# A change to a kernel

A Trainium2 kernel in raw Bass. Each change is traced through the code before it is run; then its result is given, and at the end why.

## The inputs

From the reference program:

~~~python
D_MODEL = 1024
BATCH = 1
SEQ = 512
DEPTH = 2
DEC_BATCH = 8
DEC_SEQ = 1
PAST_LEN = 1024
PAGE_SIZE = 128
N_MIXERS = 2
N_GLA_LAYERS = (DEPTH + 1) // 2
N_NSA_LAYERS = DEPTH // 2
D_FF = 4 * D_MODEL
EPS = 1e-6
GLA_HEADS = 4
GLA_DK_TOT = D_MODEL // 2
GLA_DV_TOT = D_MODEL
GLA_DK = GLA_DK_TOT // GLA_HEADS
GLA_DV = GLA_DV_TOT // GLA_HEADS
GLA_GATE_RANK = 16
GLA_TAU = 16.0
GLA_CHUNK = 64
GLA_IN = 2 * GLA_DK_TOT + 2 * GLA_DV_TOT + GLA_GATE_RANK
NSA_HEADS = 16
NSA_KV_HEADS = 4
NSA_GROUP = NSA_HEADS // NSA_KV_HEADS
HEAD_DIM = D_MODEL // NSA_HEADS
NSA_QD = NSA_HEADS * HEAD_DIM
NSA_KVD = NSA_KV_HEADS * HEAD_DIM
NSA_IN = NSA_QD + 6 * NSA_KVD + 3 * NSA_HEADS
L_CMP = 32
CMP_STRIDE = 16
CMP_HIDDEN = 4 * HEAD_DIM
L_SLC = 64
SLC_RATIO = L_SLC // CMP_STRIDE
N_SEL = 16
WINDOW = 512
NSA_QBLOCK = 64
ROT_DIM = HEAD_DIM // 4
ROPE_THETA = 500000.0
kernel_name = 'gla_nsa_hybrid_step'
~~~

The reference program's inputs, by name, type and shape:

~~~text
x_prompt: float32 [1, 512, 1024]
x_sample: float32 [8, 1, 1024]
state_gla: float32 [1, 8, 4, 128, 256]
cache_k_cmp: float32 [1, 80, 128, 4, 64]
cache_v_cmp: float32 [1, 80, 128, 4, 64]
cache_k_slc: float32 [1, 80, 128, 4, 64]
cache_v_slc: float32 [1, 80, 128, 4, 64]
cache_k_win: float32 [1, 8, 512, 4, 64]
cache_v_win: float32 [1, 8, 512, 4, 64]
page_table: int32 [8, 8]
norm_mix: float32 [2, 1024]
norm_mlp: float32 [2, 1024]
mlp_up: float32 [2, 1024, 4096]
mlp_down: float32 [2, 4096, 1024]
gla_w_in: float32 [1, 1024, 3088]
gla_w_gate2: float32 [1, 16, 512]
gla_b_gate: float32 [1, 512]
gla_g_out: float32 [1, 256]
gla_w_out: float32 [1, 1024, 1024]
nsa_w_in: float32 [1, 1024, 2608]
nsa_b_gate: float32 [1, 48]
nsa_g_q: float32 [1, 64]
nsa_g_k: float32 [1, 3, 64]
nsa_g_kcmp: float32 [1, 64]
nsa_cmp_pe: float32 [1, 2, 32, 64]
nsa_cmp_w1: float32 [1, 2, 32, 64, 256]
nsa_cmp_b1: float32 [1, 2, 256]
nsa_cmp_w2: float32 [1, 2, 256, 64]
nsa_w_out: float32 [1, 1024, 1024]
~~~

## The kernel

This version passes the check below. Parts that the changes do not touch are left out, as marked.

~~~python
import numpy as np
import concourse.bass as bass
from concourse import mybir
from contextlib import ExitStack
F32 = mybir.dt.float32
F32R = mybir.dt.float32r
BF16 = mybir.dt.bfloat16
I32 = mybir.dt.int32
ALU = mybir.AluOpType
ACT = mybir.ActivationFunctionType
AX = mybir.AxisListType
D = 1024
NP = 512
NS = 8
T = NP + NS
# ... lines 16 to 19 left out
TT = NP // 128
# ... lines 21 to 27 left out
HD = 64
KV, GQ = 4, 4
PAST = 1024
PAGE = 128
WIN = 512
CS = 16
NB = PAST // CS - 1
# ... lines 35 to 38 left out
HH = PAST // CS
RT = WIN // HH
# ... lines 41 to 50 left out
def _constant_columns():
    at = 0
# ... lines 53 to 60 left out
def _parameter_columns():
    at = 0
# ... lines 63 to 68 left out
def trunk(nc, ins, outs):
    ctx = ExitStack()
    with ctx:
        TOTAL = 53208
        N_BASE = -(-(N_CONST + N_PARAM + 2 * T + 1 + 64 + 256) // 8) * 8
        blocks, first = [], 0
        for name, n in (("residual", DC * T), ("normed_x", DC * T), ("weights", 2 * 4096), ("base", N_BASE),
                        ("phase", TOTAL - 2 * DC * T - 2 * 4096 - N_BASE)):
            blocks.append((first, ctx.enter_context(nc.sbuf_tensor(name, [128, n], F32))))
            first += n
        phase = blocks[-1][0]
        mem_base = nc.sbuf_base - 4 * TOTAL
        at = {}
        used = [0]
        def columns_of(start, n):
            first, tensor = [b for b in blocks if b[0] <= start][-1]
            return tensor[:, start - first:start - first + n]
# ... lines 86 to 90 left out
        def cols(name, start, n):
            return columns_of(at[name][0] + start, n)
# ... lines 93 to 97 left out
        rstd = carve("rstd", T)
        rstd2 = carve("rstd2", T)
        eps_col = carve("eps_col", 1)
        identb = carve("identb", 64).bitcast(BF16)
        zerosb = carve("zerosb", 256).bitcast(BF16)
        used[0] = phase
        def C(name):
            a, n = CONSTS[name]
            return const[:, a:a + n]
# ... lines 107 to 161 left out
        nq = carve("nq", DC * T).rearrange("p (c t) -> p c t", t=T)
        nk = carve("nk", 4 * T).rearrange("p (c t) -> p c t", t=T)
        kvt = carve("kvt", 5 * 12 * 128).rearrange("p (t n) -> p t n", t=5)
        gates = carve("gates", 5 * 48).rearrange("p (t n) -> p t n", t=5)
        gs = carve("gs", 3)
        kc = carve("kc", 2 * 9 * (NB + 2)).rearrange("p (c b n) -> p c b n", c=2, b=9)
# ... lines 168 to 175 left out
        vc = carve("vc", 9 * 256).rearrange("p (b n) -> p b n", b=9)
        lq = carve("lq", 2 * 1024 + 128)
# ... lines 178 to 181 left out
        def W(start, n):
            assert start + n <= 7504
            return columns_of(wk + start, n)
# ... lines 185 to 200 left out
        pst = W(0, PST * 1024).rearrange("p (s a n) -> p s a n", s=PST, a=2)
        pcs = W(5120, 2 * GQ * CW).rearrange("p (e g n) -> p e g n", e=2, g=GQ)
        pct = W(5376, 2 * 256).rearrange("p (s e q) -> p s e q", s=2, e=2)
        small = W(6640, 64)
        ptt = [kvt[:, 0:TT, start:start + 256].rearrange("p k (a q) -> p k a q", a=2) for start in (0, 256, 512, 1024)]
        kcz = kc[:, :, 8, 0:2 * CW]
        vcz = columns_of(at["rstd"][0], 2 * 2 * GQ * HD).rearrange("p (h g d) -> p h g d", h=KV, g=GQ)
        qs = part("qs", at["lq"][0], 2, 2, GQ, 128)
        ks_high = [part(f"ks_high{e}", at["ring"][0] + 2048 * e, 2, 2, 512) for e in range(2)]
# ... lines 210 to 216 stand in the diff
        scm = W(5888, NB)
        pad = W(5960, 4 * NBLK + 1)
        pair = W(6030, 4 * NBLK)
        pslc = W(6100, NBLK)
        eq = W(6120, NBLK - 3)
        drop = W(6140, NBLK - 3)
# ... lines 223 to 232 stand in the diff
                     for j, (name, offset) in enumerate((("lq", 0), ("lq", 1024), ("vc", 0), ("vc", 1024)))]
        slot = [ctx.enter_context(nc.psum_tensor(f"slot{s}", [128, 2, 512], F32)) for s in range(4)]
        OUT_BANK, CMP_BANK = 4, 5
        slot += [slot[3][:, 0:1, :], slot[3][:, 1:2, :]]
        def sem(name):
            return ctx.enter_context(nc.semaphore(name))
# ... lines 239 to 244 left out
        x_in = [sem(f"x_in{half}") for half in range(2)]
# ... lines 246 to 307 left out
        gates_saved = sem("gates_saved")
        gs_in = sem("gs_in")
# ... lines 310 to 323 left out
        vcz_lq_zero = sem("vcz_lq_zero")
# ... lines 325 to 337 left out
        pv_done = sem("pv_done")
        srows_first = sem("srows_first")
        kt_used = sem("kt_used")
# ... lines 341 to 344 left out
        o_rows_ready = sem("o_rows_ready")
# ... lines 346 to 348 left out
        srows_used = sem("srows_used")
        wrows_used = sem("wrows_used")
        kt_ready = sem("kt_ready")
# ... lines 352 to 430 left out
        for what, r, sp in compression_steps():
# ... lines 432 to 439 left out
        UNITS = DC * 2 * TT
# ... lines 441 to 470 left out
                return ps[:, 0, 0:2 * w].rearrange("p (a n) -> p a n", a=2)
            return ps[:, :, 0:w]
# ... lines 473 to 479 stand in the diff
            product(("d_pt", m), 2 + (m + 1) % 2)
        product("d_o", 0)
# ... lines 482 to 509 left out
            return ap.rearrange("p (a n) -> p a n", a=2)
        X_READ, X_GLA = DC, 2 * DC
# ... lines 512 to 518 stand in the diff
                    b = min(first + n - o, 8 * m + 8)
# ... lines 520 to 527 stand in the diff
            assert CONSTS["ident"] == (0, 128)
            sp.dma_start(const[:, 0:128], ins["const"][:, 0:128]).then_inc(ident_in, 16)
            sp.dma_start(xins, ins["x_sample"].rearrange("b o n -> b (o n)")).then_inc(ident_in, 16)
            for half in range(2):
                n = slice(512 * half, 512 * half + 512)
                sp.dma_start(xin[:, :, n], ins["x_prompt"][:, :, n].rearrange("o (t p) n -> p (o t) n", p=128))\
                    .then_inc(x_in[half], 16)
# ... lines 535 to 581 left out
            for kv in range(2):
                if kv == 0:
                    sp.wait_ge(tile_used[1], (TILE_NSA_OUT - 1) // 2)
                else:
                    sp.wait_ge(w1_rest_ready, 8)
# ... lines 587 to 595 stand in the diff
            sp.wait_ge(no_ready, GROUPS)
            for m in range(8):
                if m >= 2:
                    sp.wait_ge(wrows_used, m - 1)
# ... lines 600 to 605 left out
        def _(pool):
            chain = [0]
            def link(ins_):
                chain[0] += 1
                ins_.then_inc(pool_chain, 1)
                pool.wait_ge(pool_chain, chain[0])
            nc.gpsimd.memset(eps_col, EPS).then_inc(bf_ready, 1)
            nc.gpsimd.memset(cols("zerosb", 0, 256), 0.0).then_inc(bf_ready, 1)
            def decay_keys(h):
                pool.wait_ge(dif_exp, h + 1)
                pool.wait_ge(gz_ready, 2 * GH)
                for s in range(NSUB):
                    w = SUB * (s + 1)
                    part = kp2[:, h % 2, KOFF[s]:KOFF[s + 1]].rearrange("p (c j) -> p c j", c=TT)
                    keys = gk[:, h, 0:NP].rearrange("p (c j) -> p c j", c=TT)[:, :, 0:w]
# ... lines 621 to 676 left out
            def rows_load(r):
# ... lines 678 to 680 left out
                else:
                    src = outs[4 + 2 * kv].rearrange("l o (n s) k d -> (l o n) (s k d)", s=CS)
                    pool.dma_start(rows16[r % 2][0:NP // CS, :], src).then_inc(rows_in[r % 2], 16)
# ... lines 684 to 698 left out
            for what, n in steps():
                if what == "z" and n + 2 < len(chunks):
                    projection_rest(n + 2)
                elif what == "sw":
                    pool.wait_ge(full[where(("sw", n))[0]], where(("sw", n))[1] + 1)
                    nc.gpsimd.tensor_tensor(z4[:, n % 4, :], z4[:, n % 4, :], C("cos"), ALU.mult).then_inc(cos_ready, 1)
# ... lines 705 to 709 left out
            for r in range(10):
# ... lines 711 to 722 left out
                if r == 7:
                    pool.wait_ge(kc_ready, 5)
                    pool.wait_ge(bias_ready, 2)
                    nc.gpsimd.memset(vcz, 0.0).then_inc(vcz_lq_zero, 1)
# ... lines 727 to 739 left out
            for what, n in attention_steps():
                if what == "prep":
# ... lines 742 to 744 left out
                    if n == GROUPS - 1:
                        gather(slc_rows[0], "k_slc", 0, slc_in[0])
                elif what == "s" and n:
                    scale_rows(n - 1)
                elif what == "t" and n == UNITS - LAG:
                    scale_rows(UNITS - 1)
            for m in range(8):
# ... lines 752 to 758 stand in the diff
                    pool.wait_ge(kv_out, 160)
                    pool.wait_ge(lq_ready, 2)
                    nc.gpsimd.memset(cols("nq", 0, (CS + RT + 2) * 128), 0.0).then_inc(prob_zero, 1)
                else:
                    pool.wait_ge(srows_used, m - 1)
                gather(slc_rows[m % 2], "k_slc" if m < 4 else "v_slc", m % 4, slc_in[m % 2])
# ... lines 765 to 779 left out
        def _(act):
            chain = [0]
            def link(ins_):
                chain[0] += 1
                ins_.then_inc(act_chain, 1)
                act.wait_ge(act_chain, chain[0])
# ... lines 786 to 801 left out
            nc.scalar.activation(wgr_part[0][:, :, :], wgr, ACT.Copy).then_inc(wgr_high_ready, 1)
# ... lines 803 to 812 left out
            for c in range(DC):
                act.wait_ge(h_ready, c + 1)
                nc.scalar.activation(gh_part[0][:, c, :], hT[:, c, :], ACT.Copy).then_inc(mixed_high_ready, 1)
            ps, fr = await_product(act, "grank")
            nc.scalar.activation(halves(grank), ps[0:RANK, :, 0:HT], ACT.Copy).then_inc(grank_ready, 1)
            act.wait_ge(grank_ready, 1)
            act.sem_inc(fr, 1)
            for n in range(GH):
                ps, fr = await_product(act, ("gq", n))
                nc.scalar.activation(halves(gq[:, n, :]), tok(ps), ACT.Copy, scale=DK ** -0.5).then_inc(gz_ready, 1)
# ... lines 823 to 832 left out
            for n in range(GH):
                ps, fr = await_product(act, ("gk", n))
                nc.scalar.activation(halves(gk[:, n, :]), tok(ps), ACT.Copy).then_inc(gz_ready, 1)
# ... lines 836 to 852 left out
            for n in range(20):
# ... lines 854 to 859 left out
                nc.scalar.activation(dst, ps[0:rows, 0, 0:256], ACT.Copy).then_inc(gv_ready, 1)
# ... lines 861 to 880 left out
            def out_weights_high(n):
                nc.scalar.activation(go_high_w[n % 4][:, :, :], ring[:, (TILE_GLA_OUT + n // 4) % 2, :,
                                                                    128 * (n % 4):128 * (n % 4) + 128],
                                     ACT.Copy).then_inc(ow_high_ready, 1)
# ... lines 885 to 887 left out
            for what, h in GLA_STEPS:
                if what == "kt":
# ... lines 890 to 892 left out
                    nc.scalar.activation(kdt2[:, h % 2, :, :], ps[:, 0, :].rearrange("p (c k) -> p c k", c=TT),
                                         ACT.Copy).then_inc(kdt_ready, 1)
# ... lines 895 to 900 left out
                elif what == "o":
                    ps, fr = await_product(act, ("o", h))
                    nc.scalar.activation(go[:, 2 * h:2 * h + 2, 0:NP], ps[:, :, :], ACT.Copy).then_inc(go_ready, 1)
# ... lines 904 to 933 left out
            nc.scalar.activation(go[:, :, NP:T], od, ACT.Copy).then_inc(go_ready, 1)
# ... lines 935 to 939 left out
            nc.scalar.activation(rstd[:, 0:GH * NS], ps[:, 0, 0:GH * NS], ACT.Sqrt, bias=eps_col).then_inc(root_ready, 1)
# ... lines 941 to 944 left out
            nc.scalar.activation(go_part[0][:, :, NP:T], go[:, :, NP:T], ACT.Copy).then_inc(go_high_ready, 1)
# ... lines 946 to 958 left out
            def feed_forward(layer, x_before):
                base = TILE_FF1 if layer else TILE_FF0
                def weights_high(i, k):
# ... lines 962 to 964 left out
                    nc.scalar.activation(w_part[k % 4][0][:, :, :], ring[:, s, :, 128 * (k % 4):128 * (k % 4) + 128],
                                         ACT.Copy).then_inc(w_high_ready, 1)
# ... lines 967 to 971 left out
                for c in range(DC):
# ... lines 973 to 982 left out
                    nc.scalar.activation(h_part[0][:, c, :], gx2[:, c % 2, :], ACT.Copy).then_inc(h_high_ready, 1)
# ... lines 984 to 1011 left out
            for c in range(DC):
                act.wait_ge(h_ready, DC + c + 1)
                nc.scalar.activation(u_part[0][:, c, :], hT[:, c, :], ACT.Copy).then_inc(mixed_high_ready, 1)
# ... lines 1015 to 1023 left out
            for n, (kind, j) in enumerate(chunks):
# ... lines 1025 to 1029 left out
                nc.scalar.activation(halves(z4[:, n % 4, :]), tok(ps), ACT.Copy).then_inc(z_ready, 1)
# ... lines 1031 to 1040 left out
            nc.scalar.activation(gates[0:NS, TT, :], gates[0:NS, TT, :], ACT.Sigmoid).then_inc(gates_ready, 1)
            for what, r, sp in compression_steps():
                kv, g = r // 5, r % 5
                rows_turned = (8 if g < 4 else 2) * HH
                if what == "x":
                    if g == 0:
                        if sp == 0:
                            act.wait_ge(w1_in, 16 * (kv + 1))
                            if kv == 0:
                                act.wait_ge(full[0], where(("gates", 0))[1] + 1)
                        if kv:
                            act.wait_ge(full_mm, 8 * (r - 1) + sp + 1)
                        nc.scalar.activation(w1_part[0][:, sp::8, :], w1[:, sp::8, :], ACT.Copy).then_inc(w1_high_ready, 1)
# ... lines 1054 to 1057 left out
                    nc.scalar.activation(xt_part[0][:, sp % 2, 0:w], ps[:, 0, 0:w], ACT.Copy).then_inc(xt_high_ready, 1)
# ... lines 1059 to 1098 left out
            for what, n in exps_behind():
                if what == "prep":
# ... lines 1101 to 1107 left out
                    for e in range(2):
                        for half in (e, 1 - e):
                            nc.scalar.activation(ks_high[e][64 * half:64 * half + 64, p, :, q],
                                                 nk[64 * e:64 * e + 64, p::2, q], ACT.Copy).then_inc(ks_high_ready, 1)
# ... lines 1112 to 1129 left out
                elif what == "t":
# ... lines 1131 to 1135 left out
                    if n >= 4:
                        act.wait_ge(pv_done, n // 2 - 1)
                    nc.scalar.activation(ptt[n % 4][:, 0:t + 1, :, :].rearrange("p k a q -> p a k q"),
                                         ps[:, :, 0:128 * (t + 1)].rearrange("p a (k q) -> p a k q", q=128),
                                         ACT.Copy).then_inc(pt_ready, 1)
                    act.wait_ge(pt_ready, n + 1)
                    act.sem_inc(fr, 1)
                elif what == "ct":
                    ps, fr = await_product(act, ("ct", n))
                    if n >= 2:
                        act.wait_ge(pv_done, 4 * (n - 1))
                    nc.scalar.activation(pct[:, n % 2, :, :], ps[:, 0, 0:256].rearrange("p (e q) -> p e q", e=2),
                                         ACT.Copy).then_inc(pct_ready, 1)
# ... lines 1149 to 1151 left out
            def exp_rows(order, k, s, n):
                act.wait_ge(d_negmax, order + 1)
                nc.scalar.activation(s[:, 0:n], s[:, 0:n], ACT.Exp, scale=HD ** -0.5, bias=tiny[:, k:k + 1],
# ... lines 1155 to 1163 stand in the diff
                    exp_rows(0, 0, scm, NB)
                elif m == 18:
                    exp_rows(1, 2, ssl, 1025)
            exp_rows(2, 1, swn, 513)
            act.wait_ge(prob_zero, 1)
            for m in range(1, 4, 2):
# ... lines 1170 to 1179 stand in the diff
                act.wait_ge(dpt_odd, m // 2 + 1)
                act.sem_inc(fr, 1)
            for c in range(DC):
                nc.scalar.activation(no_part[0][:, c, 0:NP], no[:, c, 0:NP], ACT.Copy).then_inc(no_high_ready, 1)
# ... lines 1184 to 1189 left out
            nc.scalar.activation(no_part[0][:, :, NP:T], no[:, :, NP:T], ACT.Copy).then_inc(no_high_ready, 1)
            feed_forward(1, X_FF0)
        @block.vector
        def _(dve):
            chain = [0]
            def link(ins_):
                chain[0] += 1
                ins_.then_inc(dve_chain, 1)
                dve.wait_ge(dve_chain, chain[0])
# ... lines 1199 to 1211 left out
            def norm(n):
                reciprocal_root(rstd)
                for c in range(DC):
                    nc.vector.scalar_tensor_tensor(hT[:, c, :], xT[:, c, :], P("norm")[:, DC * n + c:DC * n + c + 1],
                                                   rstd, ALU.mult, ALU.mult).then_inc(h_ready, 1)
            def add_squares(n, c):
# ... lines 1218 to 1222 left out
                else:
                    dve.wait_ge(sum_ready, DC * n + c)
                    nc.vector.tensor_tensor(sq_sum, sq_sum, sqt2[:, c % 2, :], ALU.add).then_inc(sum_ready, 1)
            dve.wait_ge(ident_in, 32)
            nc.vector.tensor_copy(identb, C("ident")).then_inc(bf_ready, 1)
# ... lines 1228 to 1245 left out
            for h in range(GH):
                nc.vector.tensor_tensor_scan(cum[:, h, 0:NP], C("reset"), cum[:, h, 0:NP], 0.0,
                                             ALU.mult, ALU.add).then_inc(cum_ready, 1)
            def decay_exponents(h):
# ... lines 1250 to 1252 left out
                if h >= 2:
                    dve.wait_ge(full[3], where(("at", h - 2))[1] + 1)
# ... lines 1255 to 1277 left out
            def causal(h):
                ps, fr = await_product(dve, ("at", h))
# ... lines 1280 to 1304 left out
            for what, n in GLA_STEPS:
# ... lines 1306 to 1315 left out
                elif what == "vb":
                    ps, fr = await_product(dve, ("vb", n))
                    vb = ps.rearrange("p a (h v) -> p (a h) v", h=2)
                    for h in range(GH):
                        dve.wait_ge(s0_scaled, GH * n + h + 1)
                        nc.vector.scalar_tensor_tensor(s0[:, n, h, :], vb[:, h, :], gk[:, h, NP + n:NP + n + 1],
                                                       s0[:, n, h, :], ALU.mult, ALU.add).then_inc(s0_new, 1)
# ... lines 1323 to 1376 left out
            def feed_forward(layer, before):
# ... lines 1378 to 1381 left out
                def panel(i, last):
                    for n in range(BLOCKS):
# ... lines 1384 to 1389 left out
                        else:
# ... lines 1391 to 1395 left out
                            nc.vector.tensor_tensor(xT[:, c, :], xT[:, c, :], gx, ALU.add).then_inc(x_ready, 1)
# ... lines 1397 to 1416 left out
            nc.vector.tensor_copy(hidden_b, C("hidden").rearrange("p (t n) -> p t n", t=TT)).then_inc(mask_ready, 1)
# ... lines 1418 to 1420 left out
            def add_rotated(n):
                kind, j = chunks[n]
# ... lines 1423 to 1429 left out
                nc.vector.tensor_tensor(dst, sq4[:, n % 4, :], z4[:, n % 4, :], ALU.add).then_inc(roped, 1)
            k = 0
            for what, n in steps():
                kind, j = chunks[n]
# ... lines 1434 to 1447 left out
                elif what == "tok":
                    ps, fr = await_product(dve, ("tok", n))
                    nc.vector.tensor_copy(kvt[:, 0:TT, 128 * j:128 * j + 128], ps[:, 0, :].rearrange("p (t n) -> p t n", t=TT))
                    nc.vector.tensor_copy(kvt[0:NS, TT, 128 * j:128 * j + 128], ps[0:NS, 1, 0:128]).then_inc(kvt_ready, 1)
                    dve.wait_ge(kvt_ready, j + 1)
                    dve.sem_inc(fr, 1)
            ps, fr = await_product(dve, ("gates", 0))
# ... lines 1455 to 1462 left out
                    link(nc.vector.tensor_copy(x[:, s, 512:514], cols("zerosb", 0, 2)))
            link(nc.vector.memset(kcz, 0.0))
            for what, r, sp in compression_steps():
                kv, g = r // 5, r % 5
                nb = NB if g < 4 else NBP
                if what == "pb":
                    ps, fr = await_product(dve, ("pb", r))
                    nc.vector.tensor_tensor(hid_bias[:, 2 * r:2 * r + 2], ps[:, 0, 0:2],
                                            P("cmp_b1")[:, 2 * r:2 * r + 2], ALU.add).then_inc(bias_ready, 1)
# ... lines 1472 to 1511 left out
                elif what == "c" and kv == 1:
# ... lines 1513 to 1515 left out
                    else:
                        dve.wait_ge(vcz_lq_zero, 1)
# ... lines 1518 to 1530 left out
            for what, n in attention_steps():
                if what == "prep":
# ... lines 1533 to 1539 left out
                    for e in range(2):
                        own = slice(64 * e, 64 * e + 64)
                        nc.vector.tensor_copy(qs[own, x, e, :, :], nq[own, 4 * p:4 * p + 4, q]).then_inc(qk_ready, 1)
                    dve.wait_ge(qk_ready, 6 * n + 2)
                    for e in range(2):
                        own, other = slice(64 * e, 64 * e + 64), slice(64 - 64 * e, 128 - 64 * e)
                        nc.vector.tensor_tensor(qs[other, x, e, :, :], nq[own, 4 * p:4 * p + 4, q],
                                                qs[own, x, e, :, :].bitcast(F32), ALU.subtract).then_inc(qk_ready, 1)
                    dve.wait_ge(ks_zero_ready, n + 1)
                    dve.wait_ge(ks_high_ready, 4 * n + 4)
                    for e in range(2):
                        own = slice(64 * e, 64 * e + 64)
                        nc.vector.tensor_tensor(ks_rest[e][own, p, :, q], nk[own, p::2, q],
                                                ks_high[e][own, p, :, q].bitcast(F32), ALU.subtract).then_inc(qk_ready, 1)
# ... lines 1554 to 1580 left out
                elif what == "t" and n == UNITS - LAG:
                    row_weights(UNITS - 1)
                elif what == "pv" and n % 4 == 3:
                    p, t = n // 16, n // 4 % 4
                    ps, fr = await_product(dve, ("ao", n // 4))
                    nc.vector.tensor_copy(no[:, 4 * p:4 * p + 4, 128 * t:128 * t + 128],
                                          ps[:, 0, :].rearrange("p (g q) -> p g q", g=GQ)).then_inc(no_ready, 1)
                    dve.wait_ge(no_ready, n // 4 + 1)
# ... lines 1589 to 1600 stand in the diff
                nc.vector.tensor_scalar(tiny[:, k:k + 1], tiny[:, 8:9], -HD ** -0.5, None, ALU.mult).then_inc(d_negmax, 1)
            def one_over_sum(order, k):
                dve.wait_ge(d_exp, order + 1)
                link(nc.vector.reciprocal(tiny[:, 12 + k:13 + k], tiny[:, 4 + k:5 + k]))
            def probabilities(order, k, s, n):
                one_over_sum(order, k)
                link(nc.vector.tensor_tensor(tiny[:, 12 + k:13 + k], tiny[:, 12 + k:13 + k], gs[:, 3 - k:4 - k], ALU.mult))
                link(nc.vector.tensor_scalar(s[:, 0:n + 1], s[:, 0:n + 1], tiny[:, 12 + k:13 + k], None, ALU.mult))
                link(nc.vector.tensor_scalar(pn[:, 8 * (k - 1):8 * k], C("seq"), s[:, n:n + 1], None, ALU.mult))
# ... lines 1610 to 1634 left out
            dve.wait_ge(gs_in, 16)
# ... lines 1636 to 1657 left out
                dve.sem_inc(fr, 1)
            for c in range(DC):
                dve.wait_ge(no_high_ready, c + 1)
# ... lines 1661 to 1667 stand in the diff
            turned_o = ps[:, 0, 0:256].rearrange("q (g p o h) -> q g p o h", g=4, p=2, o=2)
            for p in range(2):
                for e in range(2):
# ... lines 1671 to 1690 left out
        def _(pe):
            mm = nc.tensor.matmul
            ident = C("ident")
            def dense(ps, weights, moving, chunks, wait=None):
# ... lines 1695 to 1701 left out
            def mean_square(n):
                pe.wait_ge(sum_ready, DC * (n + 1))
                ps, fu = claim(pe, ("ms", n))
                dense(ps, lambda k: C("mean_d"), lambda k: sq_sum, 1).then_inc(fu, 1)
# ... lines 1706 to 1716 left out
            def split_products(ps, weights, x, wait=None):
# ... lines 1718 to 1771 left out
            for what, h in GLA_STEPS:
# ... lines 1773 to 1778 left out
                elif what == "at":
# ... lines 1780 to 1782 left out
                    for c in range(TT):
                        for s in range(NSUB):
                            w = SUB * (s + 1)
                            i0 = 128 * c + SUB * s
                            last = mm(ps[0:w, 0, i0:i0 + SUB], kp2[:, h % 2, KOFF[s] + w * c:KOFF[s] + w * c + w],
                                      qp2[:, h % 2, i0:i0 + SUB], start=False, stop=c == TT - 1 and s == NSUB - 1,
                                      skip_group_check=True)
# ... lines 1790 to 1863 left out
            for what, n in steps():
                kind, j = chunks[n]
# ... lines 1866 to 1870 left out
                elif what == "nm":
                    pe.wait_ge(z_ready, n + 1)
                    ps, fu = claim(pe, ("nm", n))
                    dense(ps, lambda k: C("mean_h"), lambda k: sq4[:, n % 4, :], 1).then_inc(fu, 1)
                elif what == "sw":
                    pe.wait_ge(normed, turned[n] + 1)
                    ps, fu = claim(pe, ("sw", n))
                    dense(ps, lambda k: C("swap"), lambda k: z4[:, n % 4, :], 1).then_inc(fu, 1)
# ... lines 1879 to 1887 left out
                else:
# ... lines 1889 to 1895 left out
                    nc.tensor.transpose(ps[0:NS, 1, 0:128], src[:, NP:T], ident).then_inc(fu, 1)
            for what, r, sp in compression_steps():
# ... lines 1898 to 1949 left out
                elif what == "cn":
                    pe.wait_ge(kcz_ready, r + 1)
                    ps, fu = claim(pe, ("cn", r))
                    mm(ps[:, 0, 0:2 * w], C("mean_h"), kcq[:, 0:2 * w], start=True, stop=True).then_inc(fu, 1)
# ... lines 1954 to 1959 left out
            for what, n in attention_steps():
                if what == "cs":
# ... lines 1962 to 1964 left out
                    mm(sc, identb, hidden_b[:, t:t + 1, :].to_broadcast([128, 2 * GQ, CW]), start=True, stop=False,
                       skip_group_check=True)
                    for g in range(GQ):
                        last = mm(sc.rearrange("p (e g n) -> p e g n", e=2, g=GQ)[:, :, g, :],
                                  nq[:, 4 * p + g, 128 * t:128 * t + 128], kcz[:, p, :], start=False, stop=g == GQ - 1,
                                  skip_group_check=True)
# ... lines 1971 to 1978 left out
                elif what == "s":
# ... lines 1980 to 1992 left out
                    for a in kinds:
                        last = mm(scores[:, a, 128 * t:128 * t + 128], identb,
                                  future_b.unsqueeze(1).to_broadcast([128, a.stop - a.start, 128]), start=False, stop=True,
                                  skip_group_check=True)
# ... lines 1997 to 2004 left out
                elif what == "ao":
                    pso, fuo = claim(pe, ("ao", n))
                    pe.wait_ge(pct_ready, n + 1)
                elif what == "pv":
# ... lines 2009 to 2013 left out
                    for a in range(2):
                        for k in range(t + 1):
                            for e in range(2):
                                v = 256 * (3 + 2 * a) + HD * (2 * p + e)
                                last = mm(pso[64 * e:64 * e + 64, 0, 128 * g:128 * g + 128], kvt[:, k, v:v + HD],
                                          ptt[2 * (n % 2) + e][:, k, a, :], start=False, stop=a == 1 and k == t,
                                          skip_group_check=True)
                    last.then_inc(pv_done, 1)
                    if n % 4 == 3:
                        pe.wait_ge(pv_done, n + 1)
                        pe.sem_inc(fuo, 1)
            pe.wait_ge(free[OUT_BANK], GROUPS)
            pe.wait_ge(free[CMP_BANK], 2 * GROUPS)
            pe.wait_ge(lq_ready, 2)
# ... lines 2028 to 2043 stand in the diff
                    pe.wait_ge(win_in[g % 2], 16 * (g // 2 + 1))
                ps, fu = claim(pe, ("d_kt", m))
                src = (win_rows if half == 2 else slc_rows)[g % 2].rearrange("q (s x) -> q s x", x=256)
                for s in range(8):
                    s8 = s if half == 2 else 8 * half + s
                    last = nc.tensor.transpose(ps[:, s // 4, 128 * (s % 4):128 * (s % 4) + 128],
                                               src[:, s8, 128 * p:128 * p + 128], ident)
                last.then_inc(fu, 1)
                if p == 1 and half:
# ... lines 2053 to 2078 stand in the diff
                if m == 0:
                    pe.wait_ge(slc_ready, 1)
                elif m == 2:
                    pe.wait_ge(dp_ready, 1)
                ps, fu = claim(pe, ("d_pt", m))
                for s, part in enumerate(parts[8 * m:8 * m + 8]):
                    o = ps[:, s // 4, 128 * (s % 4):128 * (s % 4) + 128]
                    last = nc.tensor.transpose(o[0:part.shape[1], :], part, ident)
                last.then_inc(fu, 1)
# ... lines 2088 to 2118 stand in the diff
                t, columns = TILE_NSA_OUT + n // 4, slice(128 * (n % 4), 128 * (n % 4) + 128)
                pe.wait_ge(ow_rest_ready, DC + n + 1)
# ... lines 2121 to 2127 left out
            for c in range(DC):
# ... lines 2129 to 2131 left out
                nc.tensor.transpose(ps[0:NS, 1, 0:128], xT[:, c, NP:T], ident).then_inc(fu, 1)
def constants():
# ... lines 2134 to 2136 left out
    parts = [np.eye(128, dtype=np.float32), tri,
             np.where(p[None, :] > p[:, None], NEG, 0).astype(np.float32),
             np.full((128, 128), 1 / D, np.float32), np.full((128, 128), 1 / DV, np.float32), reset]
    parts.append(((p[:, None] // HD == p[None, :] // HD) / HD).astype(np.float32))
    d = p % HD
    half = HD // 8
    partner = np.where(d < half, p + half, np.where(d < 2 * half, p - half, p))
    parts.append((partner[:, None] == p[None, :]).astype(np.float32).T)
    inv = np.float32(500000.0) ** (-np.arange(half, dtype=np.float32) * np.float32(2.0) / np.float32(2 * half))
    pos = np.concatenate([np.arange(NP), np.full(NS, PAST)]).astype(np.float32)
    angle = (pos[None, :] * inv[d % half][:, None].astype(np.float32)).astype(np.float64)
    turns = (d < 2 * half)[:, None]
# ... lines 2149 to 2155 stand in the diff
    end = CS * np.arange(CW) + 2 * CS - 1
    end[NBP:] = NP
    parts.append(np.where(end[None, None, :] <= q[:, :, None], 0, NEG).astype(np.float32).reshape(128, -1))
    sel = np.zeros((NS, NS, 128), np.float32)
    sel[np.arange(NS), np.arange(NS)] = 1
    return np.concatenate(parts, 1), sel.reshape(NS, -1)
# ... lines 2162 to 2217 left out
~~~

## The check

Each version is built for the chip and then run in the instruction-level simulator with its race detector on. The run must end, and the outputs must be finite and agree with the reference within bounds. A version can fail by a data race, a semaphore race, a deadlock, NaN or inf, wrong values, a read of memory that it has not written, or a refusal by the build. The simulator fills memory that was never written with NaN and refuses most reads of bytes that still belong to an earlier tile.

## Change 1, to the kernel above

~~~diff
--- before.py
+++ after.py
@@ -210,7 +210,9 @@
         ks_rest = [part(f"ks_rest{e}", at["ring"][0] + 4096 + 2048 * e, 2, 2, 512) for e in range(2)]
         slc_rows = [cols("hT", 0, 4096), cols("kvt", 0, 4096)]
         win_rows = [cols("kvt", 4096, 2048), W(0, 2048)]
-        kt2 = [W(2048, 1024), W(3072, 1024)]
+        kt4 = [[W(2048, 1024), W(3072, 1024)], [W(6400, 1024), columns_of(at["rstd"][0], 1024)]]
+        lq4 = lq[:, 0:512].rearrange("p (x b r) -> p x b r", x=2, b=NS)
+        fold = W(6300, 32)
         sslw = W(4096, 1152)
         swnw = W(5248, 640)
         ssl, swn = sslw[:, HH:HH + 1025], swnw[:, HH:HH + 513]
@@ -223,10 +225,10 @@
         maskrow = W(6160, HH)
         pn = W(6230, 16)
         tiny = W(6250, 16)
-        prob = cols("nq", 0, (CS + RT) * 128).rearrange("p (s g o h) -> p s g o h", g=4, o=2, h=16)
-        prob_cmp = cols("nq", (CS + RT) * 128, 256).rearrange("p (x g o h) -> p x g o h", x=2, g=4, o=2)
+        prob = cols("nq", 0, (CS + RT) * 128).rearrange("p (s g o x h) -> p s g o x h", g=4, o=2, x=2, h=8)
+        prob_cmp = cols("nq", (CS + RT) * 128, 256).rearrange("p (y g o x h) -> p y g o x h", y=2, g=4, o=2, x=2, h=8)
         prob_new = cols("nq", (CS + RT + 2) * 128, 256).rearrange("p (x n) -> p x n", x=2)
-        o_rows = W(2048, 1024)[0:32, :]
+        o_rows = W(2048, 1024)
         assert 3072 + DC * T <= 7504
         no_part = [part("no_high", wk + 3072, DC, T), part("no_rest", at["no"][0], DC, T)]
         no_high_w = [part(f"no_w_high{j}", at[name][0] + offset, DC, 128)
@@ -473,7 +475,7 @@
         product("d_slc", 0)
         product("d_win", 1)
         for m in range(24):
-            if m == 8:
+            if m == 10:
                 product("imp", 2)
             product(("d_kt", m), 2 + m % 2)
         for m in range(4):
@@ -512,7 +514,7 @@
         X_FF0 = X_GLA + 4 * DC
         X_NSA = X_FF0 + DC
         def own_keys(copy, m, ps):
-            windows = ps.rearrange("p a (s g o h) -> p (a s) g o h", s=4, g=4, o=2)
+            windows = ps.rearrange("p a (s o x g h) -> p (a s) o x g h", s=4, o=2, x=2, g=4, h=8)
             for first, n, token in ((0, CS + 1, 0), (CS + 1, RT + 1, CS)):
                 for o in range(2):
                     a = max(first + 1 - o, 8 * m)
@@ -520,8 +522,9 @@
                     if a < b:
                         t = token + a - (first + 1 - o)
                         r = slice(64 * o, 64 * o + 64)
-                        yield copy(prob[r, t:t + b - a, :, o, :], windows[r, a - 8 * m:b - 8 * m, :, o, :])
-        gate_rows = nc.dram_tensor("gate_rows", [NS, 48], F32, kind="Internal").ap()
+                        for x in range(2):
+                            yield copy(prob[r, t:t + b - a, :, o, x, :], windows[r, a - 8 * m:b - 8 * m, o, x, :, :])
+        gate_rows = nc.dram_tensor("gate_rows", [2, 2, NS // 2, 24], F32, kind="Internal").ap()
         block = ctx.enter_context(nc.Block())
         @block.sync
         def _(sp):
@@ -587,9 +590,11 @@
                     sp.wait_ge(pe_sum_ready, 1)
                 sp.dma_start(w1.rearrange("p j n -> p (j n)"), ins["w1"][kv, :, :]).then_inc(w1_in, 16)
             sp.wait_ge(gates_ready, 1)
-            sp.dma_start(gate_rows[:, :], gates[0:NS, TT, :]).then_inc(gates_saved, 16)
-            sp.wait_ge(gates_saved, 16)
-            sp.dma_start(gs, gate_rows[:, :].rearrange("b (h j) -> (b h) j", j=3)).then_inc(gs_in, 16)
+            for o in range(2):
+                sp.dma_start(gate_rows[o, :, :, :].rearrange("p g x -> g p x"),
+                             gates[o:NS:2, TT, :].rearrange("b (p x) -> b p x", p=2)).then_inc(gates_saved, 16)
+            sp.wait_ge(gates_saved, 32)
+            sp.dma_start(gs, gate_rows[:, :, :, :].rearrange("o p g (h j) -> (o p g h) j", j=3)).then_inc(gs_in, 16)
             def win_load(cache, m, wait):
                 sp.dma_start(win_rows[m % 2], ins[cache][2 * (m % 4):2 * (m % 4) + 2, :].rearrange(
                     "b (n f) -> (b n) f", n=HH)).then_inc(win_in[m % 2], 16)
@@ -752,7 +757,7 @@
                 if m == 0:
                     pool.wait_ge(full[1], where(("s", UNITS - 1))[1] + 1)
                     pool.wait_ge(full[0], where(("s", UNITS - 2))[1] + 1)
-                    nc.gpsimd.memset(lq, 0.0).then_inc(vcz_lq_zero, 1)
+                    nc.gpsimd.memset(lq[:, 0:544], 0.0).then_inc(vcz_lq_zero, 1)
                     continue
                 elif m == 1:
                     pool.wait_ge(no_ready, GROUPS)
@@ -1155,9 +1160,11 @@
                                      accum_out=tiny[:, 4 + k:5 + k]).then_inc(d_exp, 1)
             for m in range(24):
                 ps, fr = await_product(act, ("d_kt", m))
-                if m >= 2:
-                    act.wait_ge(kt_used, m - 1)
-                nc.scalar.activation(kt2[m % 2], ps.rearrange("p a n -> p (a n)"), ACT.Copy).then_inc(kt_ready, 1)
+                if m == 3:
+                    act.wait_ge(pv_done, UNITS // 2)
+                if m >= 4:
+                    act.wait_ge(kt_used, m // 2 - 1)
+                nc.scalar.activation(kt4[m // 2 % 2][m % 2], ps.rearrange("p a n -> p (a n)"), ACT.Copy).then_inc(kt_ready, 1)
                 act.wait_ge(kt_ready, m + 1)
                 act.sem_inc(fr, 1)
                 if m == 2:
@@ -1170,10 +1177,13 @@
                 ps, fr = await_product(act, ("d_pt", m))
                 if m == 3:
                     for o in range(2):
-                        nc.scalar.activation(prob_cmp[0:NB, o, :, o, :], ps[0:NB, 0, 256:384].rearrange(
-                            "p (g o h) -> p g o h", g=4, o=2)[:, :, o, :], ACT.Copy)
-                    nc.scalar.activation(prob_new[0:NS, 0, :], ps[0:NS, 0, 384:512], ACT.Copy)
-                    nc.scalar.activation(prob_new[0:NS, 1, :], ps[0:NS, 1, 0:128], ACT.Copy)
+                        for x in range(2):
+                            first = 256 + 64 * o + 32 * x
+                            nc.scalar.activation(prob_cmp[0:NB, o, :, o, x, :],
+                                                 ps[0:NB, 0, first:first + 32].rearrange("p (g h) -> p g h", g=4), ACT.Copy)
+                    by_tile = lambda a, order: a.rearrange(f"p ({order}) -> p g y h", g=4, h=8)
+                    nc.scalar.activation(by_tile(prob_new[0:NS, 0, :], "g y h"), by_tile(ps[0:NS, 0, 384:512], "y g h"), ACT.Copy)
+                    nc.scalar.activation(by_tile(prob_new[0:NS, 1, :], "g y h"), by_tile(ps[0:NS, 1, 0:128], "y g h"), ACT.Copy)
                 for ins_ in own_keys(lambda dst, src: nc.scalar.activation(dst, src, ACT.Copy), m, ps):
                     last = ins_
                 last.then_inc(dpt_odd, 1)
@@ -1589,12 +1599,16 @@
                     dve.sem_inc(fr, 1)
             dve.wait_ge(vcz_lq_zero, 2)
             for p in range(2):
-                grid = lq[:, 1024 * p:1024 * p + 1152].rearrange("q (b x) -> q b x", x=144)
+                grid = lq[:, 256 * p:256 * p + 288].rearrange("q (g x) -> q g x", x=72)[:, :, 0:64]\
+                    .rearrange("q g (o r) -> q g o r", o=2)
                 for e in range(2):
-                    r = 8 * p + 4 * e
-                    last = nc.vector.tensor_copy(grid[64 * e:64 * e + 64, 0:NS, r:r + 4],
-                                                 nq[64 * e:64 * e + 64, 4 * p:4 * p + 4, NP:T].rearrange("q g b -> q b g"))
+                    last = nc.vector.tensor_copy(grid[64 * e:64 * e + 64, :, :, 4 * e:4 * e + 4],
+                                                 nq[64 * e:64 * e + 64, 4 * p:4 * p + 4, NP:T].rearrange(
+                                                     "q h (g o) -> q g o h", o=2))
             last.then_inc(lq_ready, 1)
+            link(nc.vector.tensor_tensor(fold, C("ident")[:, 0:32], C("ident")[:, 32:64], ALU.add))
+            link(nc.vector.tensor_tensor(fold, fold, C("ident")[:, 64:96], ALU.add))
+            link(nc.vector.tensor_tensor(fold, fold, C("ident")[:, 96:128], ALU.add))
             dve.wait_ge(srows_first, 1)
             def neg_maximum(k, s, n):
                 link(nc.vector.tensor_reduce(tiny[:, 8:9], s[:, 0:n], AX.X, ALU.max))
@@ -1661,7 +1675,7 @@
                 nc.vector.tensor_tensor(no_part[1][:, c, 0:NP], no[:, c, 0:NP], no_part[0][:, c, 0:NP].bitcast(F32),
                                         ALU.subtract).then_inc(no_rest_ready, 1)
             ps, fr = await_product(dve, "d_o")
-            nc.vector.tensor_copy(o_rows.rearrange("p (a n) -> p a n", a=2), ps[0:32, :, :]).then_inc(o_rows_ready, 1)
+            nc.vector.tensor_copy(o_rows.rearrange("p (a n) -> p a n", a=2), ps[:, :, :]).then_inc(o_rows_ready, 1)
             dve.wait_ge(o_rows_ready, 1)
             dve.sem_inc(fr, 1)
             ps, fr = await_product(dve, "d_ot")
@@ -2028,16 +2042,9 @@
             psl, ful = claim(pe, "d_slc")
             psw, fuw = claim(pe, "d_win")
             pe.sem_inc(srows_first, 1)
-            LQ = lambda p, b: lq[:, 1024 * p + 128 * b:1024 * p + 128 * b + 128]
-            jobs = []
-            for g in range(4):
-                for p in range(2):
-                    jobs += [(g, p, 0), (g, p, 1)]
-            for g in range(4):
-                for p in range(2):
-                    jobs.append((g, p, 2))
+            jobs = [(g, half) for g in range(4) for half in range(2)] + [(g, 2) for g in range(4)]
             def turn_keys(m):
-                g, p, half = jobs[m]
+                (g, half), p = jobs[m // 2], m % 2
                 if half == 0 and p == 0:
                     pe.wait_ge(slc_in[g % 2], 16 * (g // 2 + 1))
                 if half == 2 and p == 0:
@@ -2053,26 +2060,34 @@
                     pe.wait_ge(fu, where(("d_kt", m))[1] + 1)
                     pe.sem_inc(wrows_used if half == 2 else srows_used, 1)
             turn_keys(0)
-            for m in range(16):
-                last = mm(psw[:, 1, 0:NB + 2], LQ(m % 2, m // 2), kc[:, m % 2, m // 2, :], start=m == 0, stop=m == 15)
+            turn_keys(1)
+            for g in range(4):
+                for p in range(2):
+                    for o in range(2):
+                        r = 64 * o + 32 * p
+                        last = mm(psw[r:r + 32, 1, 0:NB + 2], lq4[:, p, 2 * g + o, :], kc[:, p, 2 * g + o, :],
+                                  start=g == 0, stop=g == 3, skip_group_check=True)
             last.then_inc(small_full, 1)
-            for m, (g, p, half) in enumerate(jobs):
-                if m == 7:
+            for n, (g, half) in enumerate(jobs):
+                if n == 4:
                     pe.wait_ge(imp_ready, 1)
                     ps, fu = claim(pe, "imp")
                     mm(ps[:, 0, 0:NB], C("group"), scm, start=True, stop=True).then_inc(fu, 1)
-                if m + 1 < len(jobs):
-                    turn_keys(m + 1)
-                pe.wait_ge(kt_ready, m + 1)
-                keys = kt2[m % 2].rearrange("q (s b n) -> q s b n", s=8, b=2)
+                if n + 1 < len(jobs):
+                    turn_keys(2 * n + 2)
+                    turn_keys(2 * n + 3)
+                pe.wait_ge(kt_ready, 2 * n + 2)
                 out = psw[:, 0, :] if half == 2 else psl[:, half, :]
-                for b in range(2):
-                    last = mm(out, LQ(p, 2 * g + b), keys[:, :, b, :], start=g == 0 and p == 0 and b == 0,
-                              stop=g == 3 and p == 1 and b == 1)
+                for o in range(2):
+                    for p in range(2):
+                        r = 64 * o + 32 * p
+                        keys = kt4[n % 2][p].rearrange("q (s b n) -> q s b n", s=8, b=2)
+                        last = mm(out[r:r + 32, :], lq4[:, p, 2 * g + o, :], keys[:, :, o, :], start=g == 0, stop=g == 3,
+                                  skip_group_check=True)
                 last.then_inc(kt_used, 1)
-                if m in (15, 23):
-                    pe.wait_ge(kt_used, m + 1)
-                    pe.sem_inc(ful if m == 15 else fuw, 1)
+                if n in (7, 11):
+                    pe.wait_ge(kt_used, n + 1)
+                    pe.sem_inc(ful if n == 7 else fuw, 1)
             parts = [sslw[:, HH * s:HH * s + 128] for s in range(CS + 1)] + \
                     [swnw[:, HH * s:HH * s + 128] for s in range(RT + 1)] + [scm, pn[:, 8:16], pn[:, 0:8]]
             for m in range(4):
@@ -2088,31 +2103,32 @@
             pso, fuo = claim(pe, "d_o")
             pe.wait_ge(dpt_ready, 2)
             pe.wait_ge(dpt_odd, 2)
+            def weigh(c, g, weights, values, start=False, stop=False):
+                return mm(pso[32 * c:32 * c + 32, g // 2, 256 * (g % 2):256 * (g % 2) + 256], weights, values,
+                          start=start, stop=stop, skip_group_check=True)
+            own = lambda p: p[:, g, :, :, :].rearrange("p o x h -> p (o x h)")
             for g in range(4):
                 pe.wait_ge(slc_in[g % 2], 16 * (g // 2 + 3))
+                values = slc_rows[g % 2].rearrange("q (s x) -> q s x", x=256)
+                for s in range(CS):
+                    last = weigh(s % 4, g, own(prob[:, s]), values[:, s, :], start=s < 4)
+                last.then_inc(srows_used, 1)
+                for e in range(2):
+                    weigh(e, g, own(prob_cmp[0:NB, e]), vc[0:NB, 2 * g + e, :])
+                for x, v in ((0, 3), (1, 5)):
+                    weigh(2 + x, g, prob_new[0:NS, x, 32 * g:32 * g + 32], kvt[0:NS, TT, 256 * v:256 * v + 256])
+            for g in range(4):
                 pe.wait_ge(win_in[g % 2], 16 * (g // 2 + 3))
-                values = slc_rows[g % 2].rearrange("q (s x) -> q s x", x=256)
                 window = win_rows[g % 2].rearrange("q (s x) -> q s x", x=256)
-                o = pso[0:32, g // 2, 256 * (g % 2):256 * (g % 2) + 256]
-                own = lambda p: p[:, g, :, :].rearrange("p o h -> p (o h)")
-                for s in range(CS):
-                    mm(o, own(prob[:, s]), values[:, s, :], start=s == 0, stop=False)
                 for s in range(RT):
-                    mm(o, own(prob[:, CS + s]), window[:, s, :], start=False, stop=False)
-                for e in range(2):
-                    mm(o, own(prob_cmp[0:NB, e]), vc[0:NB, 2 * g + e, :], start=False, stop=False)
-                for x, v in ((0, 3), (1, 5)):
-                    last = mm(o, prob_new[0:NS, x, 32 * g:32 * g + 32], kvt[0:NS, TT, 256 * v:256 * v + 256],
-                              start=False, stop=x == 1)
-                last.then_inc(pv_done, 1)
-                pe.wait_ge(pv_done, UNITS // 2 + g + 1)
-                pe.sem_inc(srows_used, 1)
-                pe.sem_inc(wrows_used, 1)
+                    last = weigh(s % 4, g, own(prob[:, CS + s]), window[:, s, :], stop=s >= 4)
+                last.then_inc(wrows_used, 1)
+            pe.wait_ge(wrows_used, 8)
             pe.sem_inc(fuo, 1)
             ps, fu = claim(pe, "d_ot")
             pe.wait_ge(o_rows_ready, 1)
             for m in range(8):
-                last = nc.tensor.transpose(ps[:, 0, 32 * m:32 * m + 32], o_rows[:, 128 * m:128 * m + 128], ident[0:32, 0:32])
+                last = mm(ps[:, 0, 32 * m:32 * m + 32], o_rows[:, 128 * m:128 * m + 128], fold, start=True, stop=True)
             last.then_inc(fu, 1)
             pe.wait_ge(no_rest_ready, DC + 1)
             for n in range(DC):
@@ -2149,7 +2165,7 @@
     parts.append(np.where(turns, np.cos(angle), 1).astype(np.float32))
     parts.append(np.where(turns, np.where((d < half)[:, None], -1, 1) * np.sin(angle), 0).astype(np.float32))
     parts.append((p[:, None] // GQ == p[None, :] // GQ).astype(np.float32))
-    parts.append((p[:, None] // 16 == np.arange(NS)[None, :]).astype(np.float32))
+    parts.append((p[:, None] // 64 + 2 * (p[:, None] // 8 % 4) == np.arange(NS)[None, :]).astype(np.float32))
     parts.append(np.broadcast_to(np.arange(2, NBLK - 1, dtype=np.float32), (128, NBLK - 3)))
     parts.append((p % (PAGE // CS)).astype(np.float32)[:, None])
     q = np.arange(NP).reshape(TT, 128).T
~~~

### Trace

1. The diff in its order.
 - Buffers: `kt2` becomes `kt4` (W 2048, 3072 and 6400, plus 1024 columns at rstd). `lq4` views 512 columns of lq. `fold` is W(6300, 32). `prob`, `prob_cmp` and `o_rows` change shape.
 - Product list: "imp" moves from before d_kt 8 to before d_kt 10.
 - `own_keys` and `gate_rows` get a new row order. SP issues two saves into gates_saved.
 - Pool: the lq memset shrinks to 544 columns.
 - ACT: the kt copies wait on pv_done and on kt_used in pairs. The m == 3 copies are reordered.
 - DVE: the lq fill and three additions into `fold` change. The o_rows copy takes 128 rows.
 - PE: jobs become pairs, and scores go to 32-row blocks. d_o is split over four row blocks and into two loops over g. d_ot becomes a matmul with `fold`.
 - Constant: the "seq" formula.

2. The lq layout. `lq4[:, p, 2g+o, r]` sits at 256p + 64g + 32o + r. The fill's grid starts at 256p with steps of 72 for g and 32 for o, then 4e and h. That gives 64g + 32o + (8g + 4e + h), so r = 8g + 4e + h. The slice ends at 256 + 288 = 544, which the memset covers. A score row is 64o + 32p + 8g + 4e + h, for sample 2g + o. The new "seq" row, `p // 64 + 2 * (p // 8 % 4)`, gives o + 2g, which agrees. The "group" rows p // 4 still group four heads.

3. The gates. Each save writes [4, 2, 24] for one o from samples o, o+2, and so on. The load flattens (o p g h), with 8 h for each p, giving 64o + 32p + 8g + h. This matches step 2. Each save adds 16 and the wait is for 32, so only both completed saves meet it. This closes.

4. The kt slots. ACT at m = 0, 1 writes the first pair and at m = 2, 3 the second. At m = 4 it waits for kt_used 1, which job n = 0 gives. At m = 23 it waits for 10, which n = 9 gives after reading pair 1. PE at n = 0 turns 2 and 3 before its wait for kt_ready 2, and those transposes do not need kt_used. At n = 4 it claims imp after d_kt 0..9, which agrees with `if m == 10`. At n = 7 kt_used is 8 and at n = 11 it is 12, matching `n + 1`. No cycle appears in these lines.

5. Does kt4[1] overwrite live data? `W(6400, 1024)` spans 6400..7424 and includes `small` at 6640. The rstd part aliases vcz. PE reaches turn_keys only after `free[OUT_BANK] >= GROUPS` and lq_ready 2, so prefill attention has been multiplied and evacuated. ACT at m = 3 also waits for pv_done 32. The 1024 columns fit rstd plus rstd2 (1040). How `small` is used is left out, but DVE's last attention copy precedes lq_ready. No overlap is shown here.

6. Scores in PSUM. Each matmul writes 32 rows at 0, 32, 64 or 96, all legal column-tile starts. `start=g == 0` occurs once per quadrant and bank for psw bank 1, each psl bank and psw bank 0. The Trainium skill's PSUM page says the first-matmul flag clears written bits over the 2 KiB bank in the written quadrants only. Different quadrants therefore stay independent, and this closes.

7. Semaphores in d_o. turn_keys gives srows_used 4 and wrows_used 4. The first g loop raises srows_used to 8 and the second raises wrows_used to 8, which meets `pe.wait_ge(wrows_used, 8)`. The value load m = 7 needs srows_used 6, reached after g = 1 of the first loop. The window load for m = 7 needs wrows_used 6, reached after g = 1 of the second. The g = 3 waits therefore end. pv_done stays at 32, and the only printed wait on it at this stage is for 32.

8. Is accumulation in d_o kept across two loops? `weigh` writes rows 32c.., bank g // 2, columns 256 * (g % 2). First loop, g = 0: s = 0..3 start quadrants 0..3 of bank 0 in columns 0..255, and s = 4..15 add. The compressed and new terms add too.

9. At g = 1, s = 0..3 again have start=True in bank 0, same quadrants, columns 256..511. By the zero-region rule this clears the bits of columns 0..255 as well, leaving their data. Then g = 2 and g = 3 do the same in bank 1.

10. Second loop, g = 0: s = 0, c = 0 has start=False on columns 0..255 with clear bits, so it overwrites. The contributions of the first loop in that quadrant are lost. s = 1, 2, 3 do the same in the others, and s = 4..7 add to the window part alone. g = 2 suffers likewise, while g = 1 and g = 3 keep their bits. In the old code each g finished all its matmuls before the next start. `skip_group_check=True` disables the group check, so the result is finite and wrong for g = 0 and 2.

11. The probability layout. `own` flattens (o x h) with strides 16, 8, 1, contiguous over 32 columns. own_keys takes source order (o x g h), and 64o + 32x + 8g + h matches step 2. prob_cmp reads 256 + 64o + 32x with (g h). Output row 16o + 8x + h is the order that the unchanged `turned_o` expects. This closes.

12. Is `fold` alive until d_ot? DVE writes W 6300..6331 before the score rows. `no_part[0]` is `part("no_high", wk + 3072, DC, T)`, columns 3072..7231 of the same region, as the assert `3072 + DC * T <= 7504` also counts. Offset 6300 - 3072 = 3228 = 6 * 520 + 108, so fold is chunk c = 6, tokens 108..139.

13. ACT writes `no_part[0][:, c, 0:NP]` for c = 0..7 after its d_pt copies. DVE waits `no_high_ready, c + 1` for every c before it copies d_o and raises o_rows_ready. PE waits for o_rows_ready before `mm(..., o_rows[...], fold, ...)`. The write at c = 6 therefore always lands before fold is read, and PE multiplies by prefill output values instead of zeros and ones. All accesses are ordered: fold's last write is linked, then d_negmax leads to ACT, and no_high_ready with o_rows_ready leads to PE. No race stands in front. Every decode attention row is wrong and finite.

14. Other legality. o_rows with 128 partitions ends at 3072, below no_high. The d_ot matmul has K = 128, M = 128, N = 32, fp32 operands in SBUF and output in PSUM. Each start clears earlier columns' bits but not their data, and nothing adds to them later. This closes.

15. Forecast. Two faults hold on every schedule: the written bits of g = 0 and 2 are cleared before the window products, and then `fold` is overwritten by no_high before d_ot. Both are ordered and finite, and both corrupt the decode outputs. Neither should stop the build or the run, so the comparison with the reference should fail.

Verdict before the run: it gives wrong values (chance of passing: 3 in 100).

### Result

The version read memory that it had not written, or went out of bounds.

~~~text
RuntimeError: Attempt to read data for sbuf tensor phase (id: 10) accessed memory that's potentially conflicting with
  - no_high_88 (line 111, 
~~~

## Trying a fix

Steps 12 and 13 found this. The cut message's reader is `phase`, likely `fold` = W(6300, 32) in d_ot; its owner no_high_88 spans W 3072..7231. A repair needs 32 columns kept until d_ot. Step 10's cleared bits are a second fault, mended by starting each d_o bank once.

~~~diff
--- before.py
+++ after.py
@@ -213,5 +213,5 @@
         kt4 = [[W(2048, 1024), W(3072, 1024)], [W(6400, 1024), columns_of(at["rstd"][0], 1024)]]
         lq4 = lq[:, 0:512].rearrange("p (x b r) -> p x b r", x=2, b=NS)
-        fold = W(6300, 32)
+        fold = lq[:, 2048:2080]
         sslw = W(4096, 1152)
         swnw = W(5248, 640)
@@ -2112,5 +2112,5 @@
                 values = slc_rows[g % 2].rearrange("q (s x) -> q s x", x=256)
                 for s in range(CS):
-                    last = weigh(s % 4, g, own(prob[:, s]), values[:, s, :], start=s < 4)
+                    last = weigh(s % 4, g, own(prob[:, s]), values[:, s, :], start=g % 2 == 0 and s < 4)
                 last.then_inc(srows_used, 1)
                 for e in range(2):
~~~

`lq` has 2176 columns. `qs` and the two `no_high_w` parts there end at 2048, and the memset ends at 544, so 2048..2079 stay free at the printed places. DVE writes them after `vcz_lq_zero` 2, as the old whole memset allowed. With starts only at g = 0 and 2, odd g finds clear bits and overwrites, and the window products add. The risk is a left-out user of the lq tail, or a value fault hidden so far. Chance of passing: 84 in 100.

The patched version passed the check.

The pass confirms both edits together. `fold` keeps its columns until d_ot, and each d_o bank is opened once, so the patch cures both faults with no added wait and gives up no part of the change. The `start` hunk moves no SBUF columns, so the refusal of the read went away with the move of `fold`. The `start` hunk was not run alone, and the patched version was not run on a chip. That no left-out line uses the lq tail while `fold` is live rests on this run. Columns from 7424 of the work region, above `W(6400, 1024)`, are unused in the printed lines and may be another place for `fold`.

## Why change 1 failed

The rule that decides the run comes from the check: most reads of bytes that still belong to another tile are refused, and a refused read stops the run there. Before the change, d_ot was a transpose that took `ident[0:32, 0:32]` from the constants, so it needed no scratch columns.

The second fault rests on the zero-region rule of the Trainium skill's PSUM page: a first-matmul flag clears the written bits of the whole bank in the written quadrants, and a later matmul without it overwrites there. Before the change, each g ended its chain before the next start.

A chip would be harmed by the code's own order: PE would multiply the decode rows by prefill output values instead of the summing matrix (not run).

The trace in hindsight. Steps 12 and 13 found the real overlap, with the right columns and order. Step 13's closing line, "Every decode attention row is wrong and finite", already took the read as allowed. Step 15 went wrong in the same way: "Neither should stop the build or the run". It assumed that an ordered overwrite can only surface as wrong values, so ownership was not tested before values.

The second fault, in steps 8 to 10, agrees with the PSUM page. It gives no message, and the failing run stopped before any comparison, so its effect alone was never run.

To carry over. When a change adds a small constant in a shared scratch region, list every differently named tensor written over its columns between its own last write and its last read. If there is one, forecast the checker's refusal of the read ahead of wrong values.
